# A change to a kernel

A Trainium2 kernel in Tile for eight cores. Each change is traced through the code before it is run; then its result is given, and at the end why.

## The inputs

From the reference program:

~~~python
D_MODEL = 1024
BATCH = 1
SEQ = 1024
DEPTH = 2
N_A = DEPTH // 2
N_B = DEPTH - N_A
MEM_LEN = 256
MEM_HEADS = 4
MEM_DH = D_MODEL // (2 * MEM_HEADS)
MEM_WIDTH = MEM_HEADS * MEM_DH
GLA_HEADS = 4
GLA_DV = D_MODEL // (2 * GLA_HEADS)
GLA_DK = GLA_DV // 2
GLA_QK = GLA_HEADS * GLA_DK
GLA_V = GLA_HEADS * GLA_DV
GLA_RANK = 16
GLA_TAU = 16.0
GLA_CHUNK = 64
NSA_HEADS = 8
NSA_GROUPS = 2
NSA_HPG = NSA_HEADS // NSA_GROUPS
NSA_DH = D_MODEL // (2 * NSA_HEADS)
NSA_WIDTH = NSA_HEADS * NSA_DH
KV_WIDTH = NSA_GROUPS * NSA_DH
CMP_BLOCK = 32
CMP_STRIDE = 16
CMP_HIDDEN = 256
SEL_BLOCK = 64
SEL_TOPN = 16
WINDOW = 512
Q_BLOCK = 128
FFN_DIM = ((8 * D_MODEL // 3 + 127) // 128) * 128
CONV_WIDTH = 3
EPS = 1e-6
A_PROJ = 2 * GLA_QK + 2 * GLA_V + GLA_RANK + MEM_WIDTH
B_PROJ = NSA_WIDTH + 3 * NSA_HEADS + MEM_WIDTH
SHARED_KV_PROJ = 6 * KV_WIDTH
kernel_name = 'yoco_gla_nsa_hybrid'
F32 = jnp.float32
~~~

The reference program's inputs, by name, type and shape, before any split over the cores:

~~~text
x: bfloat16 [1, 1024, 1024]
mem: bfloat16 [1, 256, 1024]
g_mix: bfloat16 [2, 1024]
g_ffn: bfloat16 [2, 1024]
g_mem: bfloat16 [2, 1024]
w_mem_kv: bfloat16 [2, 1024, 1024]
w_up: bfloat16 [2, 1024, 5632]
conv_w: bfloat16 [2, 3, 2816]
conv_b: bfloat16 [2, 2816]
w_down: bfloat16 [2, 2816, 1024]
a_w_in: bfloat16 [1, 1024, 2064]
a_w_alpha: bfloat16 [1, 16, 256]
a_b_alpha: bfloat16 [1, 256]
a_g_head: bfloat16 [1, 128]
a_w_out: bfloat16 [1, 1024, 1024]
g_kv: bfloat16 [1024]
w_kv: bfloat16 [1024, 768]
pe_k: bfloat16 [32, 64]
pe_v: bfloat16 [32, 64]
w_ck1: bfloat16 [2048, 256]
w_ck2: bfloat16 [256, 64]
w_cv1: bfloat16 [2048, 256]
w_cv2: bfloat16 [256, 64]
b_w_in: bfloat16 [1, 1024, 1048]
b_w_out: bfloat16 [1, 1024, 1024]
g_final: bfloat16 [1024]
~~~

## The kernel

This version passes the check below. Parts that the changes do not touch are left out, as marked.

~~~python
import math
import numpy as np
import ml_dtypes
import concourse.bass as bass
from concourse import mybir
BF = mybir.dt.bfloat16
HF = mybir.dt.float16
F32 = mybir.dt.float32
I32 = mybir.dt.int32
U16 = mybir.dt.uint16
ACT = mybir.ActivationFunctionType
ALU = mybir.AluOpType
# ... lines 13 to 31 left out
def _tables():
# ... lines 33 to 49 left out
    t["gmask"] = np.ascontiguousarray(np.tile(gm[:, None, :], (1, 4, 1))).reshape(128, 512)
    small = np.zeros((128, 16), np.float32)
# ... lines 52 to 57 left out
    ka = np.zeros((3, 35, 1024), np.float32)
    for b in range(3):
        pos = tt if b < 2 else np.concatenate([end, np.zeros(960, int)])
        ka[b, 0] = 64 * (pos // 64)
        ka[b, 1] = pos % 64
# ... lines 63 to 73 left out
def kernel(tc, ins, outs):
    nc = tc.nc
    tab = {k: nc.inline_tensor(v, name="tb_" + k) for k, v in _tables().items()}
    pid = nc.sync.partition_id()
    hh = pid // 2
    grp = pid // 4
    vpid = nc.vector.partition_id()
    vown = vpid % 2
    voth = 1 - vown
    vgrp = vpid // 4
    out = outs[0]
    MT = [(0, 128), (128, 128), (256, 96)]
    with (
        tc.sbuf_pool(name="const", bufs=1) as cp,
        tc.sbuf_pool(name="wts", bufs=1) as wp,
        tc.sbuf_pool(name="big", bufs=1) as bp,
# ... lines 90 to 97 stand in the diff
            return (eng or nc.sync).dma_start(out=dst, in_=src)
        def ctile(key, shape, dt=BF, tag=None):
            return cp.tile(shape, dt, name="c_" + key, tag=tag or "c_" + key)
        nc.scalar.preload_act_table_set("natural_log_exp_and_others")
        ident = ctile("ident", [128, 128])
        grow = ctile("grow", [16, 128])
        vecA = ctile("vecA", [36, 128])
        nc.gpsimd.memset(vecA[:], 0.0)
# ... lines 106 to 133 stand in the diff
        wM = [big(f"wM{l}", [128, 8, 192], dt=BF) for l in range(2)]
        def load_wm(l):
            src = ins["w_mem_kv"][l].rearrange("(k p) c -> p k c", p=128)
            load(wM[l][:, :, 0:128], src[:, :, bass.ds(hh * 128, 128)])
            load(wM[l][:, :, 128:192], src[:, :, bass.ds(pid * 64 + 512, 64)])
        load_wm(0)
        gmask = ctile("gmask", [128, 512], mybir.dt.uint8)
        load(gmask[:], tab["gmask"][:])
        vec = ctile("vec", [80, 128])
        nc.gpsimd.memset(vec[:], 0.0)
        load(vec[67:68, 0:64], ins["a_g_head"][:])
        wO = []
        for l, nm in ((0, "a_w_out"), (1, "b_w_out")):
            t = wp.tile([128, 8, 128], BF, name=f"wO{l}")
            wO.append(t)
        def load_wo(l, nm):
            src = ins[nm][0]
# ... lines 151 to 155 left out
        load(vec[24:26, :], ins["g_ffn"][:, bass.ds(pid * 128, 128)])
        load(vec[68:69, :], ins["g_final"].rearrange("(o c) -> o c", o=1))
        for mt, (o, m) in enumerate(MT):
            load(vec[26 + mt * 6:32 + mt * 6, 0:m], ins["conv_w"][:, :, o:o + m].rearrange("l j p -> (l j) p"))
            load(vec[44 + mt * 2:46 + mt * 2, 0:m], ins["conv_b"][:, o:o + m])
        load_wm(1)
        load(vec[16:24, :], ins["g_kv"].rearrange("(k p) -> k p", p=128))
        identh = cp.tile([128, 128], HF, name="identh")
        nc.vector.tensor_copy(identh[:], ident[:])
        ones = ctile("ones", [128, 128])
        nc.gpsimd.memset(ones[:], 1.0)
        scanm = ctile("scanm", [128, 512], F32, "t0")
        nc.gpsimd.memset(scanm[:], 1.0)
        nc.gpsimd.memset(scanm[:].rearrange("p (c t) -> p c t", t=64)[:, :, 0:1], 0.0)
        halfc = cp.tile([128, 8], F32, name="halfc")
        nc.gpsimd.memset(halfc[:], -0.5)
# ... lines 172 to 179 stand in the diff
            nc.gpsimd.memset(t[:], 0.0)
            attb.append(t)
        u2 = []
        for H in range(2):
            t = cp.tile([128, 512], HF, name=f"u2_{H}")
            nc.gpsimd.memset(t[96:128, :], 0.0)
            u2.append(t)
        Vp = cp.tile([128, 8, 2, 65], HF, name="Vp")
        nc.gpsimd.memset(Vp[:], 1.0)
        vcp = cp.tile([64, 65], HF, name="vcp")
        nc.gpsimd.memset(vcp[:], 1.0)
        nc.gpsimd.memset(vcp[:, 0:64], 0.0)
        kp_s = cp.tile([99, 1024], HF, name="kp_s")
        kp_w = cp.tile([99, 1024], HF, name="kp_w")
        kp_c = cp.tile([99, 64], HF, name="kp_c")
        nc.gpsimd.memset(kp_c[0:64, :], 0.0)
        qp = cp.tile([99, 1024], HF, name="qp")
        gmixf = ctile("gmixf", [128, 16], F32)
# ... lines 198 to 213 left out
        balf, nbalf, gheadf, gfin = vecAf[:, 32:33], vecAf[:, 33:34], vecf[0:64, 67:68], vecf[:, 68:69]
        def after(insts, ref):
            for t in insts:
                tc.add_manual_dep(t.ins, ref.ins.name, mybir.DependencyInfo(mybir.DependencyClass.Sync, mybir.DependencyReason.DATA))
        def load_ffn(l, ref=None):
            wu = wp.tile([128, 8, 704], BF, name=f"wu{l}", tag="wu")
            src = ins["w_up"][l].rearrange("(k p) c -> p k c", p=128)
# ... lines 221 to 236 left out
        def rsqrt(dst, ms, scale, n):
# ... lines 238 to 243 left out
            for it in range(3):
                nc.vector.tensor_tensor(t, y, y, ALU.mult)
                nc.vector.tensor_tensor(t, t, hv, ALU.mult)
                nc.vector.scalar_tensor_tensor(dst if it == 2 else y, t, 1.5, y, ALU.add, ALU.mult)
        def rsqrt_act(dst, ms, n):
            v = kp.tile([128, 8], F32, name="rsa")
            nc.scalar.activation(v[:, 0:n], ms, ACT.Ln, scale=1.0 / 1024, bias=bln[:, 1:2])
            nc.scalar.activation(dst, v[:, 0:n], ACT.Exp, scale=-0.5)
        def sbc_from(s4):
            hl = kp.tile([128, 2, 4], BF, name="s_hl")
            nc.vector.tensor_copy(hl[:, 0, :], s4[:])
            nc.vector.tensor_tensor(hl[:, 1, :], s4[:], hl[:, 0, :], ALU.subtract)
            ps = psum("ps_sbc")
            for i in range(4):
                for e in range(2):
                    nc.tensor.matmul(ps[:, i * 128:(i + 1) * 128], lhsT=hl[:, e, i:i + 1].broadcast_to([128, 128]), rhs=ident[:], start=e == 0, stop=e == 1)
            sb = kp.tile([128, 512], F32, name="sbc", bufs=3)
            nc.scalar.copy(sb[:], ps[:])
# ... lines 262 to 267 stand in the diff
                junk = kp.tile([128, 1024], BF, name="junk", tag="f", bufs=8)
# ... lines 269 to 293 stand in the diff
            for i in range(2):
# ... lines 295 to 301 stand in the diff
            st = kp.tile([128, 1], F32, name="st0")
            junk = kp.tile([128, 1024], BF, name="junk2", tag="f", bufs=8)
            nc.scalar.activation(junk[:], xw[:], ACT.Square, accum_out=st[:])
            sg = kp.tile([128, 8, 1], F32, name="sg0")
            gather(sg[:], st[:], "c0")
            rsqrt_act(s_all[:], sg[:].rearrange("p r o -> p (r o)"), 8)
        def x_norm(H):
# ... lines 309 to 315 stand in the diff
                ps = psum("ps_xT", HF, 1024)
                for k2 in range(2):
                    k = kk * 2 + k2
                    for i in range(4):
# ... lines 320 to 329 stand in the diff
                nc.tensor.matmul(ps[0:m, :], lhsT=W[:, k, c0:c0 + m], rhs=xg[:, k, 0:512], start=k == 0, stop=k == 7)
        def mem_p1(mqT, mkT):
            nm = kp.tile([128, 4], F32, name="nm_m")
            for j in range(2):
                ps = psum("ps_ms")
                for i in range(2):
                    q = j * 2 + i
                    nc.tensor.matmul(ps[:, i * 256:(i + 1) * 256], lhsT=mqT[:, q * 128:(q + 1) * 128], rhs=mkT[:], start=True, stop=True)
                nc.vector.tensor_reduce(nm[:, 2 * j:2 * j + 2], ps[:].rearrange("p (i m) -> p i m", i=2), AX.X, ALU.max, negate=True)
            nmb = kp.tile([128, 4], BF, name="nmb_m")
            nc.vector.tensor_copy(nmb[:], nm[:])
            return nmb
        def mem_p2(mqT, mkT, nmb):
            psr = psum("ps_mr")
            for q in range(4):
                nc.tensor.matmul(psr[0:1, q * 128:(q + 1) * 128], lhsT=nmb[:, q:q + 1], rhs=ident[:], start=True, stop=True)
            nmr = kp.tile([1, 512], BF, name="nmr_m", tag="h", bufs=19)
            nc.scalar.copy(nmr[:], psr[0:1, :])
            pt = kp.tile([128, 2, 512], HF, name="pt_m", tag="f", bufs=8)
            for i in range(2):
                ps = psum("ps_mst")
                nc.tensor.matmul(ps[:], lhsT=mkT[:, i * 128:(i + 1) * 128], rhs=mqT[:], start=True, stop=False)
                nc.tensor.matmul(ps[:], lhsT=ones[0:1, :], rhs=nmr[:], start=False, stop=True)
                nc.scalar.activation(pt[:, i, :], ps[:], ACT.Exp, scale=128 ** -0.5)
            return pt
        def mem_p3(pt, mv):
            ps = psum("ps_mo")
            pv = ps[:, 0:260].rearrange("p (q d) -> p q d", q=4)
            for q in range(4):
                for i in range(2):
                    nc.tensor.matmul(pv[:, q, :], lhsT=pt[:, i, q * 128:(q + 1) * 128], rhs=mv[:, i, :], start=i == 0, stop=i == 1)
            rc = kp.tile([128, 4, 1], F32, name="rc_m")
            nc.vector.reciprocal(rc[:], pv[:, :, 64:65])
            ob = kp.tile([128, 4, 64], HF, name="ob_m")
            nc.vector.tensor_tensor(ob[:], pv[:, :, 0:64], rc[:].broadcast_to([128, 4, 64]), ALU.mult)
            return ob
        def mem_t(ob, ps):
            for q in range(4):
                nc.tensor.matmul(ps[64:128, q * 128:(q + 1) * 128], lhsT=ob[:, q, :], rhs=identh[:], start=True, stop=True)
        def gather(dst, src, stream):
            with tc.collective(replica_groups=G8, shared_outs=[dst], sems=1, stream=stream) as cc:
                (recv,) = cc.sems
                inc = cc.remote_dma_broadcast_einops(dst, src, remote_sem=recv, repeat="R p f -> S p R f")
                cc.wait_inc(recv, inc, acquire=[dst])
        class Sent:
            pass
        def send_x(ps, gcol, nm, H):
# ... lines 377 to 382 left out
            h.xw = kp.tile([128, 520], U16, name="xb", bufs=3)
# ... lines 384 to 390 left out
        def put_stat(h, dst, n):
            ps = psum("ps_st")
            for i in range(n // 128):
                nc.tensor.matmul(ps[:, i:i + 1], lhsT=h.sq[:, i * 128:(i + 1) * 128], rhs=ones[:, 0:1], start=True, stop=True)
            nc.vector.tensor_copy(dst.bitcast(F32), ps[:, 0:n // 128])
        def send_stat(h):
            put_stat(h, h.xw[:, 512:520], 512)
            h.xr = big(f"xg_{h.nm}{h.H}", [128, 8, 520], "xg", 3, U16)
            h.xg = h.xr[:].bitcast(HF)
            gather(h.xr[:], h.xw[:], f"x{h.H}")
        def recv_stat(fg, n):
            k = n // 128
            ms = kp.tile([128, 4], F32, name="msx")
            nc.vector.tensor_reduce(ms[:, 0:k], fg[:, :, n:n + 2 * k].bitcast(F32).rearrange("p r i -> p i r"), AX.X, ALU.add)
            s4 = kp.tile([128, 4], F32, name="s4x", bufs=4)
            rsqrt(s4[:, 0:k], ms[:, 0:k], 1.0 / 1024, k)
            return s4
        def scales(h):
            h.s4 = recv_stat(h.xr, 512)
# ... lines 410 to 539 stand in the diff
                ps = psum("ps_xo", BF, 1024)
                for i in range(4):
                    nc.tensor.transpose(ps[:, i * 128:(i + 1) * 128], xo[:, H * 4 + i, :], ident[:])
                t = kp.tile([128, 512], F32, name=f"xc{H}", tag="xc", bufs=4)
                nc.scalar.copy(t[:], ps[:, 0:512])
# ... lines 545 to 553 left out
        def out_proj(l, H):
            g = vecf[:, 24 + l:25 + l]
            ps = add_proj([(wO[l][:, k, :], omgs[l, H][:, k, :]) for k in range(8)], f"op{l}")
            return send_x(ps, g, f"f{l}", H)
        halo = {}
        refs = {}
# ... lines 560 to 623 left out
        def down(l, H, W, mid=None, c0=0, n=512):
# ... lines 625 to 627 left out
        L1 = {}
        def l1_loads():
# ... lines 630 to 641 left out
            wc1 = cp.tile([128, 32, 64], BF, name="wc1", tag="t2")
# ... lines 643 to 646 left out
            load(wc2[64:128], ins["w_cv2"].rearrange("(r p) d -> p r d", p=64))
            pe = kp.tile([32, 128], BF, name="pe", bufs=1)
            load(pe[:, 0:64], ins["pe_k"][:])
            load(pe[:, 64:128], ins["pe_v"][:])
            for pos, idx in ((0, 2), (64, 4), (128, 0), (192, 1), (256, 3), (320, 5)):
                load(wB[:, :, pos:pos + 64], wkv[:, :, bass.ds(grp * 64 + idx * 128, 64)])
            bwin = ins["b_w_in"][0].rearrange("(k p) c -> p k c", p=128)
            load(wB[:, :, 384:387], bwin[:, :, bass.ds(pid * 3 + 512, 3)])
            load(wB[:, :, 392:456], bwin[:, :, bass.ds(pid * 64, 64)])
            load(wB[:, :, 456:584], bwin[:, :, bass.ds(hh * 128 + 536, 128)])
            load_wo(1, "b_w_out")
            L1.update(wB=wB, masks=masks, cmask=cmask, cmaskT=cmaskT, wc1=wc1, wc2=wc2, pe=pe)
        def fold(k, ref):
            wB = L1["wB"]
            L1["wBh"] = wBh = wB[:].bitcast(HF)
            with tc.issue_after(ref.ins):
                nc.vector.tensor_scalar(wBh[:, k, 0:384], wB[:, k, 0:384], vecf[:, 16 + k:17 + k], None, ALU.mult)
# ... lines 664 to 683 stand in the diff
            xg = h.xg
            cs = slice(H * 512, H * 512 + 512)
            om = kp.tile([128, 512], HF, name="om")
            ps_kc = psum("ps_kcvc")
            proj(ps_kc, wB, 128, 128, xg)
            ps = psum("ps_ksw")
            proj(ps, wB, 0, 128, xg)
            ps_q = psum("ps_q")
# ... lines 692 to 704 stand in the diff
            for b in range(2):
                r0 = 64 * b
                ps = psum("ps_hid")
# ... lines 708 to 714 stand in the diff
            nc.vector.tensor_tensor(g1[:], g1[:], hb[:], ALU.mult)
            nc.scalar.activation(g1[:], g1[:], ACT.Tanh, scale=math.sqrt(2.0 / math.pi))
            hs = kp.tile([128, 32], HF, name="hs")
            nc.vector.scalar_tensor_tensor(hs[:], g1[:], 1.0, hb[:], ALU.add, ALU.mult)
            hg = kp.tile([128, 8, 32], HF, name="hg")
            gather(hg[:], hs[:], f"h{H}")
            yield
            gl = kp.tile([128, 4, 3], F32, name="gl")
            for i2 in range(2):
                ps = psum("ps_vv")
                pv = ps[:, 0:264].rearrange("p (i c) -> p i c", i=2)
                for i in range(2):
                    tt = i2 * 2 + i
                    for k in range(8):
                        nc.tensor.matmul(pv[:, i, 0:131], lhsT=xg[:, k, tt * 128:(tt + 1) * 128], rhs=wB[:, k, 256:387], start=k == 0, stop=k == 7)
                kt0 = H * 4 + i2 * 2
                sc = s4[:, i2 * 2:i2 * 2 + 2].unsqueeze(2)
# ... lines 732 to 739 left out
            mqT = kp.tile([128, 512], HF, name="mqT", tag="h", bufs=19)
# ... lines 741 to 744 left out
            for qq in range(4):
                qi = H * 4 + qq
# ... lines 747 to 785 left out
            for qq in range(4):
                qi = H * 4 + qq
# ... lines 788 to 793 left out
            nmb = kp.tile([128, 4, 3], BF, name="nmb")
# ... lines 795 to 833 left out
            for q2 in range(2):
                ps = psum("ps_pv")
                pv = ps[:, 0:390].rearrange("p (q b d) -> p q b d", q=2, b=3)
                for q1_ in range(2):
                    qq = q2 * 2 + q1_
                    qi = H * 4 + qq
# ... lines 840 to 846 left out
                wg = kp.tile([128, 2, 3], F32, name="wg")
# ... lines 848 to 850 left out
                ob = kp.tile([128, 2, 3, 64], HF, name="ob")
# ... lines 852 to 857 left out
            omg = big(f"omg1_{H}", [128, 8, 512], "u", 6)
# ... lines 859 to 862 left out
        def fin_mm(H, c0, n, mid=None):
# ... lines 864 to 873 left out
        def fin_out(h):
            H, c0, n = h.H, h.c0, h.n
            k = n // 128
            ob = kp.tile([128, 520], U16, name="xb", bufs=3)
# ... lines 878 to 880 left out
            nc.vector.tensor_copy(ob[:, 0:n].bitcast(HF), ps[:, 0:n])
            put_stat(h, ob[:, n:n + 2 * k], n)
            fg = big(f"fg{H}{c0}", [128, 8, n + 2 * k], "u", 6, U16)
            fgh = fg[:].bitcast(HF)
            gather(fg[:], ob[:, 0:n + 2 * k], f"fin{H}{c0}")
            ms = kp.tile([128, 4], F32, name="msx")
            nc.vector.tensor_reduce(ms[:, 0:k], fg[:, :, n:n + 2 * k].bitcast(F32).rearrange("p r i -> p i r"), AX.X, ALU.add)
            s4 = kp.tile([128, 4], F32, name="s4x", bufs=4)
            rsqrt_act(s4[:, 0:k], ms[:, 0:k], k)
            fo = big(f"fo{H}{c0}", [128, k, 1024], "xg", 3, BF)
            dst = out[0, H * 512 + c0:H * 512 + c0 + n, :].rearrange("(i p) d -> p i d", p=128)
            for i in range(k):
                o_ = fo[:, i, :].rearrange("p (r f) -> p r f", r=8)
                nc.vector.tensor_scalar(o_, fgh[:, :, i * 128:(i + 1) * 128], s4[:, i:i + 1], None, ALU.mult)
                (nc.sync if i % 2 == 0 else nc.scalar).dma_start(out=dst[:, i], in_=fo[:, i, :])
        def run(g, n=1):
# ... lines 897 to 963 stand in the diff
        fold(2, refs["a", 0, 0, 1])
        l1_prep()
        run(up0)
        fold(3, refs["a", 0, 0, 2])
        run(up0)
        fold(4, refs["a", 0, 0, 2])
        up1 = ffn_up(0, 1, f1, W0)
        run(up1, 3)
        fold(5, refs["a", 0, 1, 0])
        fold(6, refs["a", 0, 1, 0])
        run(up1)
        fold(7, refs["a", 0, 1, 1])
        h0 = send_x(down(0, 0, W0), None, "l1", 0)
        run(up1)
        send_stat(h0)
        run(up1)
        n0 = nsa(0, h0)
# ... lines 981 to 999 left out
        f0 = out_proj(1, 0)
# ... lines 1001 to 1005 left out
        up0 = ffn_up(1, 0, f0, W1)
# ... lines 1007 to 1010 left out
        f1 = out_proj(1, 1)
# ... lines 1012 to 1023 left out
~~~

## The check

Each version is built for the chip and then run in the instruction-level simulator with its race detector on. The run must end, and the outputs must be finite and agree with the reference within bounds. A version can fail by a data race, a semaphore race, a deadlock, NaN or inf, wrong values, a read of memory that it has not written, or a refusal by the build. The simulator fills memory that was never written with NaN and refuses most reads of bytes that still belong to an earlier tile. Tile gives a tile its slot at its first write; tiles of one tag take their slots in the order in which the code first writes them, while other ready work may be reordered; a deadlock over slots is found when the kernel is built.

## Change 1, to the kernel above

~~~diff
--- before.py
+++ after.py
@@ -90,8 +90,13 @@
         tc.sbuf_pool(name="work", bufs=2) as kp,
         tc.psum_pool(name="psum", bufs=8) as pp,
     ):
-        def psum(name, dt=F32, n=512):
-            return pp.tile([128, n], dt, name=name, tag="ps")
+        turn = [0]
+        split = [True]
+        def psum(name, dt=F32, n=512, held=False):
+            if not split[0]:
+                turn[0] += 1
+                held = turn[0] % 4 == 0
+            return pp.tile([128, n], dt, name=name, tag="pl" if held else "ps", bufs=2 if held else 6)
         def big(name, shape, tag="u", bufs=6, dt=HF):
             return bp.tile(shape, dt, name=name, tag=tag, bufs=bufs)
         def load(dst, src, eng=None):
@@ -106,28 +111,28 @@
         xt = [big(f"xt{H}", [128, 4, 1024], dt=BF) for H in range(2)]
         xr = ins["x"][0].rearrange("(h i p) d -> h p i d", h=2, p=128)
         xw = kp.tile([128, 1024], BF, name="xw", tag="f", bufs=8)
+        awin = ins["a_w_in"][0].rearrange("(k p) c -> p k c", p=128)
+        wA = wp.tile([128, 8, 464], BF, name="wA")
+        walpha = ctile("walpha", [16, 128])
+        small = ctile("small", [128, 16], F32)
+        load(xw[:], ins["x"][0, bass.ds(pid * 128, 128), :])
+        load(xt[0][:, 0:2, :], xr[0][:, 0:2, :])
+        load(xt[0][:, 2:4, :], xr[0][:, 2:4, :])
         load(ident[:], tab["ident"][:], nc.scalar)
-        load(xw[:], ins["x"][0, bass.ds(pid * 128, 128), :])
-        for i2 in range(2):
-            load(xt[0][:, 2 * i2:2 * i2 + 2, :], xr[0][:, 2 * i2:2 * i2 + 2, :], nc.scalar)
-        load(grow[:], ins["g_mix"].rearrange("l (k p) -> (l k) p", p=128))
-        walpha = ctile("walpha", [16, 128])
-        wA = wp.tile([128, 8, 464], BF, name="wA")
-        awin = ins["a_w_in"][0].rearrange("(k p) c -> p k c", p=128)
+        load(grow[:], ins["g_mix"].rearrange("l (k p) -> (l k) p", p=128), nc.scalar)
         load(wA[:, :, 320:336], awin[:, :, 1536:1552])
         load(wA[:, :, 256:320], awin[:, :, bass.ds(pid * 64 + 1024, 64)])
         load(wA[:, :, 0:64], awin[:, :, bass.ds(hh * 64, 64)])
         load(wA[:, :, 64:128], awin[:, :, bass.ds(hh * 64 + 256, 64)])
+        load(xt[1][:, 0:2, :], xr[1][:, 0:2, :])
+        load(xt[1][:, 2:4, :], xr[1][:, 2:4, :])
         load(walpha[:, 0:64], ins["a_w_alpha"][0])
         load(walpha[:, 64:128], ins["a_w_alpha"][0])
         load(vecA[32:33, 0:64], ins["a_b_alpha"][:])
         load(vecA[32:33, 64:128], ins["a_b_alpha"][:])
         load(vecA[0:16, :], ins["g_mem"].rearrange("l (k p) -> (l k) p", p=128))
-        small = ctile("small", [128, 16], F32)
         load(small[:], tab["small"][:])
         load(wA[:, :, 128:256], awin[:, :, bass.ds(hh * 128 + 512, 128)])
-        for i2 in range(2):
-            load(xt[1][:, 2 * i2:2 * i2 + 2, :], xr[1][:, 2 * i2:2 * i2 + 2, :])
         memt = big("memt", [128, 2, 1024], dt=BF)
         load(memt[:], ins["mem"][0].rearrange("(i p) d -> p i d", p=128))
         load(wA[:, :, 336:464], awin[:, :, bass.ds(hh * 128 + 1552, 128)])
@@ -172,8 +177,9 @@
         bln = cp.tile([128, 2], F32, name="bln")
         nc.gpsimd.memset(bln[:, 0:1], 1.0)
         nc.gpsimd.memset(bln[:, 1:2], EPS)
-        Sst = cp.tile([64, 9, 128], F32, name="Sst", tag="t2")
-        nc.gpsimd.memset(Sst[:, 0, :], 0.0)
+        Sc = cp.tile([64, 2, 1024], HF, name="Sc", tag="t2")
+        wz = kp.tile([128, 512], BF, name="wz", tag="h", bufs=19)
+        nc.vector.memset(wz[:], 0.0)
         attb = []
         for H in range(2):
             t = cp.tile([128, 512], HF, name=f"attn{H}", tag=f"t{3 + H}")
@@ -262,6 +268,10 @@
             return sb
         memT = big("memT", [128, 8, 256])
         memn = big("memn", [128, 2, 1024])
+        def warm(n):
+            ps = psum("ps_warm")
+            for _ in range(n):
+                nc.tensor.matmul(ps[:], lhsT=wz[:, 0:128], rhs=wz[:], start=True, stop=True)
         def mem_stat():
             mss = kp.tile([128, 2], F32, name="mss")
             for i in range(2):
@@ -269,25 +279,30 @@
                 nc.scalar.activation(junk[:], memt[:, i, :], ACT.Square, accum_out=mss[:, i:i + 1])
             msc = cp.tile([128, 2], F32, name="msc")
             rsqrt_act(msc[:], mss[:], 2)
+            return msc
+        def mem_norm(msc):
             for i in range(2):
-                nc.gpsimd.tensor_scalar(memn[:, i, :], memt[:, i, :], msc[:, i:i + 1], 1.0, ALU.mult, ALU.mult)
+                nc.vector.tensor_scalar(memn[:, i, :], memt[:, i, :], msc[:, i:i + 1], None, ALU.mult)
         def mem_prep():
             for i in range(2):
                 ps = psum("ps_mt", HF, 1024)
                 for k in range(8):
                     nc.tensor.transpose(ps[:, k * 128:(k + 1) * 128], memn[:, i, k * 128:(k + 1) * 128], identh[:])
-                nc.scalar.copy(memT[:, :, i * 128:(i + 1) * 128], ps[:].rearrange("p (k t) -> p k t", k=8))
+                (nc.scalar.copy if i == 0 else nc.vector.tensor_copy)(memT[:, :, i * 128:(i + 1) * 128], ps[:].rearrange("p (k t) -> p k t", k=8))
         def mem_fold(l):
             wg = wM[l][:].bitcast(HF)
             for k in range(8):
                 nc.gpsimd.tensor_scalar(wg[:, k, :], wM[l][:, k, :], vecAf[:, l * 8 + k:l * 8 + k + 1], 1.0, ALU.mult, ALU.mult)
-        def mem_kv(l):
+        def mem_k(l):
             wg = wM[l][:].bitcast(HF)
             ps = psum("ps_mk")
             for k in range(8):
                 nc.tensor.matmul(ps[:, 0:256], lhsT=wg[:, k, 0:128], rhs=memT[:, k, :], start=k == 0, stop=k == 7)
             mkT = cp.tile([128, 256], HF, name=f"mkT{l}")
             nc.vector.tensor_copy(mkT[:], ps[:, 0:256])
+            return mkT
+        def mem_v(l):
+            wg = wM[l][:].bitcast(HF)
             mv = cp.tile([128, 2, 65], HF, name=f"mv{l}")
             nc.vector.memset(mv[:], 1.0)
             ps = psum("ps_mv")
@@ -295,7 +310,7 @@
                 for k in range(8):
                     nc.tensor.matmul(ps[:, i * 64:(i + 1) * 64], lhsT=memT[:, k, i * 128:(i + 1) * 128], rhs=wg[:, k, 128:192], start=k == 0, stop=k == 7)
             nc.vector.tensor_copy(mv[:, :, 0:64], ps[:, 0:128].rearrange("p (i c) -> p i c", i=2))
-            return mkT, mv
+            return mv
         xg0 = []
         s_all = cp.tile([128, 8], F32, name="s_all")
         def x_stat():
@@ -309,7 +324,7 @@
             xn = xt[H][:].bitcast(HF)
             for i in range(4):
                 nc.vector.tensor_scalar(xn[:, i, :], xt[H][:, i, :], s_all[:, H * 4 + i:H * 4 + i + 1], None, ALU.mult)
-        def x_prep(H):
+        def x_prep(H, on_act):
             xn = xt[H][:].bitcast(HF)
             xg = big(f"xg0_{H}", [128, 8, 512], "xg", 3)
             for kk in range(4):
@@ -320,10 +335,11 @@
                         nc.tensor.transpose(ps[:, k2 * 512 + i * 128:k2 * 512 + (i + 1) * 128], xn[:, i, k * 128:(k + 1) * 128], identh[:])
                 for k2 in range(2):
                     k = kk * 2 + k2
-                    if k2 == 0:
-                        nc.vector.tensor_scalar(xg[:, k, :], ps[:, 0:512], gmixf[:, k:k + 1], None, ALU.mult)
+                    src = ps[:, k2 * 512:(k2 + 1) * 512]
+                    if k in on_act:
+                        nc.scalar.activation(xg[:, k, :], src, ACT.Copy, scale=gmixf[:, k:k + 1])
                     else:
-                        nc.scalar.activation(xg[:, k, :], ps[:, 512:1024], ACT.Copy, scale=gmixf[:, k:k + 1])
+                        nc.vector.tensor_scalar(xg[:, k, :], src, gmixf[:, k:k + 1], None, ALU.mult)
             xg0.append(xg)
         def proj(ps, W, c0, m, xg):
             for k in range(8):
@@ -410,130 +426,140 @@
             h.sbc = sbc_from(h.s4)
         omgs = {}
         mk = {}
-        def gla(H):
-            xg = xg0[H]
-            om = kp.tile([128, 512], HF, name="om")
-            ps_r = psum("ps_r")
-            proj(ps_r, wA, 256, 80, xg)
-            alr = kp.tile([16, 512], HF, name="alr", tag="h", bufs=19)
-            nc.scalar.copy(alr[:], ps_r[64:80, :])
-            rT = kp.tile([64, 512], HF, name="rT", tag="h", bufs=19)
-            nc.scalar.copy(rT[:], ps_r[0:64, :])
-            yield 1
-            ps_qk = psum("ps_qk")
-            proj(ps_qk, wA, 0, 128, xg)
-            yield 2
-            ps_z = psum("ps_z")
-            nc.tensor.matmul(ps_z[:], lhsT=walpha[:], rhs=alr[:], start=True, stop=True)
-            ab = kp.tile([128, 512], F32, name="ab", tag="f", bufs=8)
-            nc.scalar.activation(ab[:], ps_z[:], ACT.Abs, bias=balf)
-            mn = kp.tile([128, 512], F32, name="mn", tag="f", bufs=8)
-            nc.scalar.activation(mn[:], ps_z[:], ACT.Relu, scale=-1.0, bias=nbalf)
-            nc.scalar.activation(ab[:], ab[:], ACT.Exp, scale=-1.0)
-            nc.scalar.activation(ab[:], ab[:], ACT.Ln, bias=bln[:, 0:1])
-            yield 3
-            nc.vector.tensor_tensor(mn[:], mn[:], ab[:], ALU.add)
-            b = kp.tile([128, 512], F32, name="bcs", tag="f", bufs=8)
-            nc.vector.tensor_tensor_scan(b[:], scanm[:], mn[:], 0.0, ALU.mult, ALU.subtract)
-            b3 = b[:].rearrange("p (c t) -> p c t", t=64)
-            bm = kp.tile([128, 512], F32, name="bm", tag="f", bufs=8)
-            nc.vector.tensor_tensor(bm[:].rearrange("p (c t) -> p c t", t=64), b3, b3[:, :, 31:32].broadcast_to([128, 8, 64]), ALU.subtract)
-            E = kp.tile([128, 512], F32, name="E", tag="f", bufs=8)
-            nc.scalar.activation(E[:], bm[:], ACT.Exp, scale=small[:, 0:1], bias=small[:, 1:2])
-            lm = kp.tile([64, 8, 1], F32, name="lm")
-            nc.vector.tensor_tensor(lm[:], b3[0:64, :, 63:64], b3[0:64, :, 31:32], ALU.subtract)
-            Fk = kp.tile([64, 8, 1], F32, name="Fk")
-            nc.scalar.activation(Fk[:], lm[:], ACT.Exp, scale=1.0 / 16)
-            Mq = kp.tile([64, 8, 1], F32, name="Mq")
-            nc.scalar.activation(Mq[:], b3[0:64, :, 31:32], ACT.Exp, scale=1.0 / 16)
-            Dc = kp.tile([64, 8, 1], F32, name="Dc")
-            nc.scalar.activation(Dc[:], b3[0:64, :, 63:64], ACT.Exp, scale=1.0 / 16)
-            yield 4
-            ps_v = psum("ps_v")
-            for i in range(4):
-                for k in range(8):
-                    nc.tensor.matmul(ps_v[:, i * 128:(i + 1) * 128], lhsT=xg[:, k, i * 128:(i + 1) * 128], rhs=wA[:, k, 128:256], start=k == 0, stop=k == 7)
-            yield 5
-            vt = kp.tile([128, 4, 128], HF, name="vt", tag="h", bufs=19)
-            pv4 = ps_v[:].rearrange("p (i s e) -> p i s e", i=4, s=2)
-            nc.vector.tensor_copy(vt[:, :, 0:64], pv4[:, :, bass.ds(vown, 1), :].rearrange("p i o e -> p i (o e)"))
-            nc.vector.tensor_copy(vt[:, :, 64:128], pv4[:, :, bass.ds(voth, 1), :].rearrange("p i o e -> p i (o e)"))
-            yield 6
-            qt = kp.tile([64, 512], BF, name="qt", tag="h", bufs=19)
-            kt = kp.tile([64, 512], BF, name="kt", tag="h", bufs=19)
-            kh = kp.tile([64, 512], BF, name="kh", tag="h", bufs=19)
-            qi = kp.tile([64, 512], BF, name="qi", tag="h", bufs=19)
-            nc.vector.tensor_tensor(kt[:], ps_qk[64:128, :], E[64:128, :], ALU.mult)
-            nc.vector.tensor_tensor(kh[:].rearrange("p (c t) -> p c t", t=64), kt[:].rearrange("p (c t) -> p c t", t=64), Fk[:].broadcast_to([64, 8, 64]), ALU.mult)
-            nc.vector.tensor_tensor(qt[:], ps_qk[0:64, :], E[0:64, :], ALU.mult)
-            nc.gpsimd.tensor_tensor(qi[:].rearrange("p (c t) -> p c t", t=64), qt[:].rearrange("p (c t) -> p c t", t=64), Mq[:].broadcast_to([64, 8, 64]), ALU.mult)
-            yield 7
-            ps_q = psum("ps_mq")
-            proj(ps_q, wA, 336, 128, xg)
-            mqT = kp.tile([128, 512], HF, name="mqT", tag="h", bufs=19)
-            nc.scalar.copy(mqT[:], ps_q[:])
-            sg = kp.tile([64, 512], F32, name="sgr", tag="f", bufs=8)
-            nc.vector.tensor_scalar(sg[:], rT[:], -80.0, None, ALU.max)
-            nc.scalar.activation(sg[:], sg[:], ACT.Exp, scale=-1.0)
-            nc.scalar.activation(sg[:], sg[:], ACT.Ln, bias=bln[0:64, 0:1])
-            yield 8
-            ps_kt = psum("ps_kt", BF, 1024)
-            for i in range(4):
-                nc.tensor.transpose(ps_kt[:, i * 64:(i + 1) * 64], kh[:, i * 128:(i + 1) * 128], ident[0:64, 0:64])
-            kht = kp.tile([128, 4, 64], BF, name="kht")
-            nc.scalar.copy(kht[:], ps_kt[:, 0:256].rearrange("p (i d) -> p i d", i=4))
-            ps_a = psum("ps_a")
-            for i in range(4):
-                nc.tensor.matmul(ps_a[:, i * 128:(i + 1) * 128], lhsT=kt[:, i * 128:(i + 1) * 128], rhs=qt[:, i * 128:(i + 1) * 128], start=True, stop=True)
-            nc.vector.copy_predicated(attb[H][:], gmask[:], ps_a[:])
-            yield 9
-            kvs = [psum(f"ps_kv{j}") for j in range(2)]
-            for i in range(4):
-                for j in range(2):
-                    nc.tensor.matmul(kvs[j][0:64, i * 128:(i + 1) * 128], lhsT=kht[64 * j:64 * j + 64, i, :], rhs=vt[64 * j:64 * j + 64, i, :], start=True, stop=True)
-            Sb = kp.tile([64, 8, 128], HF, name="Sb", bufs=1)
-            if H == 1:
-                nc.scalar.copy(Sb[:, 0, :], Sst[:, 8, :])
-            for c in range(8):
-                src = 8 if (H == 1 and c == 0) else c
-                i, j = c // 2, c % 2
-                nc.vector.scalar_tensor_tensor(Sst[:, c + 1, :], Sst[:, src, :], Dc[:, c, :], kvs[j][0:64, i * 128:(i + 1) * 128], ALU.mult, ALU.add)
-            if H == 0:
-                nc.scalar.copy(Sb[:, 0:4, :], Sst[:, 0:4, :])
-            else:
-                nc.scalar.copy(Sb[:, 1:4, :], Sst[:, 1:4, :])
-            nc.scalar.copy(Sb[:, 4:8, :], Sst[:, 4:8, :])
-            yield 10
-            nmb = mem_p1(mqT, mk[0][0])
-            yield 11
-            pt = mem_p2(mqT, mk[0][0], nmb)
-            yield 12
-            ps_o = psum("ps_o")
-            for i in range(4):
-                nc.tensor.matmul(ps_o[:, i * 128:(i + 1) * 128], lhsT=vt[:, i, :], rhs=attb[H][:, i * 128:(i + 1) * 128], start=True, stop=False)
-                for j in range(2):
-                    c = 2 * i + j
-                    nc.tensor.matmul(ps_o[:, c * 64:(c + 1) * 64], lhsT=Sb[:, c, :], rhs=qi[:, c * 64:(c + 1) * 64], start=False, stop=j == 1)
-            osq = kp.tile([128, 512], BF, name="osq", tag="h", bufs=19)
-            nc.scalar.activation(osq[:], ps_o[:], ACT.Square)
-            og = kp.tile([64, 512], F32, name="og", tag="f", bufs=8)
-            nc.vector.scalar_tensor_tensor(og[:], ps_o[0:64, :], gheadf, rT[:], ALU.mult, ALU.mult)
-            yield 13
-            ob = mem_p3(pt, mk[0][1])
-            yield 14
-            ps_n = psum("ps_n")
-            nc.tensor.matmul(ps_n[0:64, :], lhsT=ones[:, 0:64], rhs=osq[:], start=True, stop=True)
-            rs = kp.tile([64, 512], F32, name="rs", tag="f", bufs=8)
-            nc.scalar.activation(rs[:], ps_n[0:64, :], ACT.Ln, scale=1.0 / 128, bias=bln[0:64, 1:2])
-            nc.vector.scalar_tensor_tensor(rs[:], rs[:], 0.5, sg[:], ALU.mult, ALU.add)
-            nc.scalar.activation(rs[:], rs[:], ACT.Exp, scale=-1.0)
-            ps_m = psum("ps_mT")
-            mem_t(ob, ps_m)
-            nc.scalar.copy(om[64:128, :], ps_m[64:128, :])
-            nc.vector.tensor_tensor(om[0:64, :], og[:], rs[:], ALU.mult)
-            omg = big(f"omg0_{H}", [128, 8, 512], "u", 6)
-            gather(omg[:], om[:], f"o{H}")
-            omgs[0, H] = omg
+        class Gla:
+            def __init__(self, H):
+                self.H, self.xg = H, xg0[H]
+                self.om = kp.tile([128, 512], HF, name="om")
+            def r(self):
+                ps_r = psum("ps_r")
+                proj(ps_r, wA, 256, 80, self.xg)
+                self.alr = kp.tile([16, 512], HF, name="alr", tag="h", bufs=19)
+                nc.scalar.copy(self.alr[:], ps_r[64:80, :])
+                self.rT = kp.tile([64, 512], HF, name="rT", tag="h", bufs=19)
+                nc.scalar.copy(self.rT[:], ps_r[0:64, :])
+            def qk(self):
+                self.ps_qk = psum("ps_qk", held=True)
+                proj(self.ps_qk, wA, 0, 128, self.xg)
+            def z(self):
+                ps_z = psum("ps_z")
+                nc.tensor.matmul(ps_z[:], lhsT=walpha[:], rhs=self.alr[:], start=True, stop=True)
+                ab = kp.tile([128, 512], F32, name="ab", tag="f", bufs=8)
+                nc.scalar.activation(ab[:], ps_z[:], ACT.Abs, bias=balf)
+                mn = kp.tile([128, 512], F32, name="mn", tag="f", bufs=8)
+                nc.scalar.activation(mn[:], ps_z[:], ACT.Relu, scale=-1.0, bias=nbalf)
+                nc.scalar.activation(ab[:], ab[:], ACT.Exp, scale=-1.0)
+                nc.scalar.activation(ab[:], ab[:], ACT.Ln, bias=bln[:, 0:1])
+                self.mn, self.ab = mn, ab
+            def dec(self):
+                mn = self.mn
+                nc.vector.tensor_tensor(mn[:], mn[:], self.ab[:], ALU.add)
+                b = kp.tile([128, 512], F32, name="bcs", tag="f", bufs=8)
+                nc.vector.tensor_tensor_scan(b[:], scanm[:], mn[:], 0.0, ALU.mult, ALU.subtract)
+                self.b3 = b3 = b[:].rearrange("p (c t) -> p c t", t=64)
+                self.bm = bm = kp.tile([128, 512], F32, name="bm", tag="f", bufs=8)
+                nc.vector.tensor_tensor(bm[:].rearrange("p (c t) -> p c t", t=64), b3, b3[:, :, 31:32].broadcast_to([128, 8, 64]), ALU.subtract)
+                self.lm = lm = kp.tile([64, 8, 1], F32, name="lm")
+                nc.vector.tensor_tensor(lm[:], b3[0:64, :, 63:64], b3[0:64, :, 31:32], ALU.subtract)
+            def ex(self):
+                b3 = self.b3
+                self.E = kp.tile([128, 512], F32, name="E", tag="f", bufs=8)
+                nc.scalar.activation(self.E[:], self.bm[:], ACT.Exp, scale=small[:, 0:1], bias=small[:, 1:2])
+                self.Fk = kp.tile([64, 8, 1], F32, name="Fk")
+                nc.scalar.activation(self.Fk[:], self.lm[:], ACT.Exp, scale=1.0 / 16)
+                self.Mq = kp.tile([64, 8, 1], F32, name="Mq")
+                nc.scalar.activation(self.Mq[:], b3[0:64, :, 31:32], ACT.Exp, scale=1.0 / 16)
+                self.Dc = kp.tile([64, 8, 1], F32, name="Dc")
+                nc.scalar.activation(self.Dc[:], b3[0:64, :, 63:64], ACT.Exp, scale=1.0 / 16)
+                self.Dz = kp.tile([64, 512], F32, name="Dz", tag="f", bufs=8)
+                d3 = self.Dz[:].rearrange("p (e c) -> p e c", c=8)
+                nc.gpsimd.tensor_copy(d3, self.Dc[:].rearrange("p c o -> p o c").broadcast_to([64, 64, 8]))
+                nc.gpsimd.memset(d3[:, :, 0:1], 0.0)
+            def v(self):
+                self.ps_v = ps_v = psum("ps_v")
+                for i in range(4):
+                    for k in range(8):
+                        nc.tensor.matmul(ps_v[:, i * 128:(i + 1) * 128], lhsT=self.xg[:, k, i * 128:(i + 1) * 128], rhs=wA[:, k, 128:256], start=k == 0, stop=k == 7)
+            def vt_(self):
+                self.vt = vt = kp.tile([128, 4, 128], HF, name="vt", tag="h", bufs=19)
+                pv4 = self.ps_v[:].rearrange("p (i s e) -> p i s e", i=4, s=2)
+                nc.vector.tensor_copy(vt[:, :, 0:64], pv4[:, :, bass.ds(vown, 1), :].rearrange("p i o e -> p i (o e)"))
+                nc.vector.tensor_copy(vt[:, :, 64:128], pv4[:, :, bass.ds(voth, 1), :].rearrange("p i o e -> p i (o e)"))
+            def kq(self):
+                self.qt, self.kt, self.kh, self.qi = (kp.tile([64, 512], BF, name=n_, tag="h", bufs=19) for n_ in ("qt", "kt", "kh", "qi"))
+                c3 = lambda a: a[:].rearrange("p (c t) -> p c t", t=64)
+                E, ps_qk = self.E, self.ps_qk
+                nc.vector.tensor_tensor(self.kt[:], ps_qk[64:128, :], E[64:128, :], ALU.mult)
+                nc.vector.tensor_tensor(self.qt[:], ps_qk[0:64, :], E[0:64, :], ALU.mult)
+                nc.vector.tensor_tensor(c3(self.kh), c3(self.kt), self.Fk[:].broadcast_to([64, 8, 64]), ALU.mult)
+                nc.gpsimd.tensor_tensor(c3(self.qi), c3(self.qt), self.Mq[:].broadcast_to([64, 8, 64]), ALU.mult)
+            def mq(self):
+                ps_q = psum("ps_mq")
+                proj(ps_q, wA, 336, 128, self.xg)
+                self.mqT = kp.tile([128, 512], HF, name="mqT", tag="h", bufs=19)
+                nc.scalar.copy(self.mqT[:], ps_q[:])
+            def sig(self):
+                self.sg = sg = kp.tile([64, 512], F32, name="sgr", tag="f", bufs=8)
+                nc.vector.tensor_scalar(sg[:], self.rT[:], -80.0, None, ALU.max)
+                nc.scalar.activation(sg[:], sg[:], ACT.Exp, scale=-1.0)
+                nc.scalar.activation(sg[:], sg[:], ACT.Ln, bias=bln[0:64, 0:1])
+            def ka(self):
+                ps_kt = psum("ps_kt", BF, 1024)
+                for i in range(4):
+                    nc.tensor.transpose(ps_kt[:, i * 64:(i + 1) * 64], self.kh[:, i * 128:(i + 1) * 128], ident[0:64, 0:64])
+                self.kht = kp.tile([128, 4, 64], BF, name="kht")
+                nc.scalar.copy(self.kht[:], ps_kt[:, 0:256].rearrange("p (i d) -> p i d", i=4))
+                ps_a = psum("ps_a")
+                for i in range(4):
+                    nc.tensor.matmul(ps_a[:, i * 128:(i + 1) * 128], lhsT=self.kt[:, i * 128:(i + 1) * 128], rhs=self.qt[:, i * 128:(i + 1) * 128], start=True, stop=True)
+                nc.vector.copy_predicated(attb[self.H][:], gmask[:], ps_a[:])
+            def kv(self):
+                for eh in range(2):
+                    ps = psum(f"ps_kv{eh}", held=True)
+                    p3 = ps[0:64, :].rearrange("p (e c) -> p e c", c=8)
+                    for c in range(8):
+                        i, j = c // 2, c % 2
+                        nc.tensor.matmul(p3[:, :, c], lhsT=self.kht[64 * j:64 * j + 64, i, :], rhs=self.vt[64 * j:64 * j + 64, i, eh * 64:(eh + 1) * 64], start=True, stop=True)
+                    if self.H == 1:
+                        prev = Sc[:, 0, :].rearrange("p (e c) -> p e c", c=8)[:, eh * 64:(eh + 1) * 64, 7]
+                        nc.vector.scalar_tensor_tensor(p3[:, :, 0], prev, self.Dc[:, 0, :], p3[:, :, 0], ALU.mult, ALU.add)
+                    nc.vector.tensor_tensor_scan(Sc[:, self.H, eh * 512:(eh + 1) * 512], self.Dz[:], ps[0:64, :], 0.0, ALU.mult, ALU.add)
+            def ms(self):
+                self.nmb = mem_p1(self.mqT, mk[0][0])
+            def p2(self):
+                self.pt = mem_p2(self.mqT, mk[0][0], self.nmb)
+            def o(self):
+                H = self.H
+                ps_o = psum("ps_o")
+                S = [Sc[:, h, :].rearrange("p (e c) -> p e c", c=8) for h in range(2)]
+                for i in range(4):
+                    nc.tensor.matmul(ps_o[:, i * 128:(i + 1) * 128], lhsT=self.vt[:, i, :], rhs=attb[H][:, i * 128:(i + 1) * 128], start=True, stop=False)
+                    for j in range(2):
+                        c = 2 * i + j
+                        if H == 0 and c == 0:
+                            continue
+                        st = S[H][:, :, c - 1] if c else S[0][:, :, 7]
+                        nc.tensor.matmul(ps_o[:, c * 64:(c + 1) * 64], lhsT=st, rhs=self.qi[:, c * 64:(c + 1) * 64], start=False, stop=j == 1)
+                self.osq = osq = kp.tile([128, 512], BF, name="osq", tag="h", bufs=19)
+                nc.scalar.activation(osq[:], ps_o[:], ACT.Square)
+                self.og = kp.tile([64, 512], F32, name="og", tag="f", bufs=8)
+                nc.vector.scalar_tensor_tensor(self.og[:], ps_o[0:64, :], gheadf, self.rT[:], ALU.mult, ALU.mult)
+            def p3(self):
+                self.ob = mem_p3(self.pt, mk[0][1])
+            def n(self):
+                ps_n = psum("ps_n")
+                nc.tensor.matmul(ps_n[0:64, :], lhsT=ones[:, 0:64], rhs=self.osq[:], start=True, stop=True)
+                self.rs = rs = kp.tile([64, 512], F32, name="rs", tag="f", bufs=8)
+                nc.scalar.activation(rs[:], ps_n[0:64, :], ACT.Ln, scale=1.0 / 128, bias=bln[0:64, 1:2])
+                nc.vector.scalar_tensor_tensor(rs[:], rs[:], 0.5, self.sg[:], ALU.mult, ALU.add)
+                nc.scalar.activation(rs[:], rs[:], ACT.Exp, scale=-1.0)
+            def fin(self):
+                ps_m = psum("ps_mT")
+                mem_t(self.ob, ps_m)
+                nc.scalar.copy(self.om[64:128, :], ps_m[64:128, :])
+                nc.vector.tensor_tensor(self.om[0:64, :], self.og[:], self.rs[:], ALU.mult)
+                omg = big(f"omg0_{self.H}", [128, 8, 512], "u", 6)
+                gather(omg[:], self.om[:], f"o{self.H}")
+                omgs[0, self.H] = omg
         xcur = []
         def x_own():
             for H in range(2):
@@ -664,20 +690,11 @@
                 nc.vector.tensor_scalar(wBh[:, k, 384:387], wB[:, k, 384:387], gmixf[:, 8 + k:9 + k], None, ALU.mult)
                 nc.vector.tensor_scalar(wBh[:, k, 392:584], wB[:, k, 392:584], gmixf[:, 8 + k:9 + k], None, ALU.mult)
         def l1_prep():
-            wc1 = L1["wc1"]
             ps = psum("ps_pe", BF, 1024)
             nc.tensor.transpose(ps[:, 0:32], L1["pe"][:], ident[0:32, 0:32])
-            peT = cp.tile([128, 32], BF, name="peT")
-            nc.scalar.copy(peT[:], ps[:, 0:32])
-            pebias = cp.tile([128, 1], F32, name="pebias")
-            for b in range(2):
-                r0 = 64 * b
-                ps = psum("ps_peb")
-                for j in range(32):
-                    nc.tensor.matmul(ps[r0:r0 + 64, 0:1], lhsT=wc1[r0:r0 + 64, j, :], rhs=peT[r0:r0 + 64, j:j + 1], start=j == 0, stop=j == 31)
-                nc.vector.tensor_copy(pebias[r0:r0 + 64, :], ps[r0:r0 + 64, 0:1])
-            L1["pebias"] = pebias
-            L1["kcvc"] = cp.tile([128, 1024], HF, name="kcvc", tag="t0")
+            L1["kcvc"] = cp.tile([128, 1056], HF, name="kcvc", tag="t0")
+            nc.scalar.copy(L1["kcvc"][:, 0:32], ps[:, 0:32])
+            L1["pebias"] = cp.tile([128, 1], F32, name="pebias")
         def nsa(H, h):
             wB, wc1, wc2, masks, cmask, cmaskT, pebias = (L1[k] for k in ("wBh", "wc1", "wc2", "masks", "cmask", "cmaskT", "pebias"))
             kcvc = L1["kcvc"]
@@ -692,13 +709,13 @@
             proj(ps_q, wB, 392, 64, xg)
             scales(h)
             sbc, s4 = h.sbc, h.s4
-            refs["kc", H] = nc.vector.tensor_tensor(kcvc[:, cs], ps_kc[:], sbc[:], ALU.mult)
+            refs["kc", H] = nc.vector.tensor_tensor(kcvc[:, 32 + H * 512:544 + H * 512], ps_kc[:], sbc[:], ALU.mult)
             nc.vector.scalar_tensor_tensor(qp[0:64, cs], ps_q[0:64, :], 0.125, sbc[0:64, :], ALU.mult, ALU.mult)
             nc.vector.tensor_tensor(kp_s[0:64, cs], ps[0:64, :], sbc[0:64, :], ALU.mult)
             nc.vector.tensor_tensor(kp_w[0:64, cs], ps[64:128, :], sbc[64:128, :], ALU.mult)
             yield
             kc3 = kcvc[:].rearrange("p (n s) -> p s n", s=16)
-            n0, nn = (0, 31) if H == 0 else (31, 32)
+            n0, nn, f0 = (0, 33, 2) if H == 0 else (33, 32, 0)
             hb = kp.tile([128, 32], F32, name="hb")
             if H == 0:
                 nc.vector.memset(hb[:], 0.0)
@@ -708,7 +725,9 @@
                 for j in range(32):
                     sh = j // 16
                     nc.tensor.matmul(ps[r0:r0 + 64, 0:nn], lhsT=wc1[r0:r0 + 64, j, :], rhs=kc3[r0:r0 + 64, j % 16, n0 + sh:n0 + sh + nn], start=j == 0, stop=j == 31)
-                nc.vector.tensor_scalar(hb[r0:r0 + 64, 0:nn], ps[r0:r0 + 64, 0:nn], pebias[r0:r0 + 64, :], None, ALU.add)
+                if H == 0:
+                    nc.vector.tensor_copy(pebias[r0:r0 + 64, :], ps[r0:r0 + 64, 0:1])
+                nc.vector.tensor_scalar(hb[r0:r0 + 64, 0:nn - f0], ps[r0:r0 + 64, f0:nn], pebias[r0:r0 + 64, :], None, ALU.add)
             g1 = kp.tile([128, 32], F32, name="g1")
             nc.vector.tensor_tensor(g1[:], hb[:], hb[:], ALU.mult)
             nc.vector.tensor_scalar(g1[:], g1[:], 0.044715, 1.0, ALU.mult, ALU.add)
@@ -897,67 +916,74 @@
             for _ in range(n):
                 next(g, None)
         EN = mybir.EngineType
-        g = [None, None]
-        def upto(H, k):
-            for y in g[H]:
-                if y == k:
-                    return
         with tc.manual_schedule(engines={EN.PE, EN.DVE, EN.Activation}):
+            warm(11)
+            x_stat()
             gmix_prep()
-            x_stat()
             x_norm(0)
-            x_prep(0)
-            g[0] = gla(0)
-            upto(0, 2)
+            x_prep(0, (1, 3, 5, 7))
+            A = Gla(0)
+            A.r()
+            x_norm(1)
+            A.qk()
             vecA_prep()
-            upto(0, 3)
-            x_norm(1)
-            upto(0, 5)
-            upto(0, 6)
-            x_prep(1)
-            g[1] = gla(1)
-            upto(0, 7)
-            upto(1, 1)
-            upto(1, 2)
-            upto(1, 3)
-            mem_stat()
-            upto(0, 8)
-            upto(1, 4)
+            A.z()
+            x_prep(1, (5, 7))
+            B = Gla(1)
+            msc = mem_stat()
+            A.dec()
+            A.ex()
+            A.v()
+            B.r()
+            A.vt_()
             mem_fold(0)
-            upto(0, 9)
-            upto(1, 5)
+            B.qk()
+            A.kq()
+            mem_norm(msc)
+            B.z()
+            A.ka()
+            B.v()
+            A.kv()
             mem_prep()
-            upto(0, 10)
-            upto(1, 6)
-            upto(1, 7)
-            mk[0] = mem_kv(0)
-            upto(0, 11)
-            upto(1, 8)
-            upto(1, 9)
+            B.dec()
+            B.ex()
+            A.mq()
+            A.sig()
+            B.vt_()
+            B.mq()
+            mk[0] = (mem_k(0), mem_v(0))
+            B.kq()
+            A.ms()
+            B.ka()
             vec_prep()
-            upto(0, 12)
-            upto(1, 10)
-            upto(0, 13)
-            upto(0, 14)
-            upto(1, 11)
-            upto(0, 15)
-            upto(1, 12)
+            A.o()
+            B.kv()
+            A.p2()
+            B.sig()
+            B.ms()
+            A.n()
+            A.p3()
+            B.p2()
+            A.fin()
+            B.o()
             x_own()
-            upto(1, 13)
             W0 = load_ffn(0)
             W0 = W0 + (build_dg(0, nc.gpsimd),)
             l1_loads()
             mem_fold(1)
-            mk[1] = mem_kv(1)
-            upto(1, 14)
-            upto(1, 15)
+            B.n()
+            B.p3()
+            B.fin()
             f0 = out_proj(0, 0)
+            mkT1 = mem_k(1)
             send_stat(f0)
+            mk[1] = (mkT1, mem_v(1))
+            f1 = out_proj(0, 1)
+        split[0] = False
         up0 = ffn_up(0, 0, f0, W0)
-        run(up0, 2)
-        f1 = out_proj(0, 1)
         run(up0)
         send_stat(f1)
+        run(up0, 2)
         fold(0, refs["a", 0, 0, 0])
         run(up0)
         fold(1, refs["a", 0, 0, 1])
~~~

### Trace

1. The hunks in order.
 - `psum` gets two tags: "ps" with 6 buffers and "pl" with 2. After `split[0] = False`, every fourth tile goes to "pl".
 - The loads are reordered, and some tiles are declared earlier.
 - `Sst` (F32) becomes `Sc = cp.tile([64, 2, 1024], HF, ... tag="t2")`. `wz` is new, in tag "h".
 - `warm` is new. `mem_norm` is split off and moved to VectorE. `mem_kv` is split into `mem_k` and `mem_v`. `x_prep` takes `on_act`.
 - The generator `gla` becomes class `Gla`. Its state recurrence becomes one scan per half of e, with new `Dz` (tag "f") and a new PSUM layout.
 - `l1_prep` and `nsa`: `kcvc` grows to 1056 columns, its first 32 holding pe. `pebias` now comes out of the hidden matmul.
 - The driver order is new, and `f1 = out_proj(0, 1)` moves ahead of `ffn_up`.

2. PSUM space. A `[128, 512]` F32 tile or a `[128, 1024]` HF tile is 2048 bytes, one bank. 6 + 2 = 8 banks, which fits exactly.

3. Can "pl" deadlock in the first part? The order of held tiles is A.qk, B.qk, A.kv eh=0, A.kv eh=1, B.kv eh=0, B.kv eh=1. `A.kq()` reads the first tile before `A.kv()`, so one slot is free while B.qk keeps the other until `B.kq()`. A.kv eh=0 takes the free slot; its scan is its last reader; eh=1 takes the slot after that. Slots come from a free pool, not a fixed rotation, so eh=1 need not wait for B.qk. The scan follows A.kq on VectorE and needs only `Dz` and the matmuls. No cycle.

4. The "f" tag, 8 slots. A.z has `ab`, `mn`; then A.dec has `bcs`, `bm`; A.ex has `E`, `Dz`. `mn` and `ab` die in dec, `bm` and `bcs` in ex. Late in the order `sgr`, `og`, `pt`, `rs` of A stand with `sgr`, `pt` of B: six. That fits. In "h", `wz` dies after `warm(11)`, and about seven long-lived tiles per H stay below 19.

5. Do the scan values match the old recurrence? Columns are e*8 + c. `d3` holds Dc[c] for each e, and `nc.gpsimd.memset(d3[:, :, 0:1], 0.0)` restarts at c=0.
 - H=0: state at c=0 is kv0, at c=1 Dc[1]*kv0 + kv1, at c=7 the full sum. The old `Sst[:, c + 1]` is the same.
 - H=1: `prev` is Sc[:, 0] at c=7, times Dc[0], added to column 0 before the scan. The same again.
 - In `o`, `S[H][:, :, c - 1]` is the state before chunk c. H=1, c=0 takes `S[0][:, :, 7]`; H=0, c=0 is skipped where the old state was zero. The values agree.

6. Operands of the scan and of the in-place add. The scan reads `Dz` in SBUF and `ps` in PSUM: one PSUM tensor input. The in-place add reads `prev` from SBUF and one PSUM tensor, and writes F32 to PSUM. These are legal. `Dz` is written by GpSimd from SBUF `Dc`, not PSUM, and Tile's dependency on it orders the memset after the copy.

7. The matmuls of `kv`. The old lines were `kvs = [psum(f"ps_kv{j}") for j in range(2)]` and `kvs[j][0:64, ...]`: the bank was chosen by j, the row half of `kht` and `vt`. The new lines allocate `ps = psum(f"ps_kv{eh}", held=True)` and loop `for c in range(8)` with `i, j = c // 2, c % 2`, writing `p3[:, :, c]`.
 - c=0: j=0, operands at partitions 0 to 63, output partitions 0 to 63, columns 0, 8, ..., 504.
 - c=1: j=1, operands at partitions 64 to 127, output partitions 0 to 63 of the same bank, columns 1, 9, ..., 505.
 - c=4: j=0 again; c=7: j=1, columns 7, 15, ..., 511.
 So consecutive matmuls alternate between row tile 0 and row tile 64 with one column range, and all eight write one bank in quadrants 0 and 1.

8. Question: does anything order c=0's writes before c=1's? Both are TensorE instructions. The Trainium skill's PSUM page states that different row tiles may not access one PSUM bank at the same time, that the chip does not restrict it, and that software must synchronise them. Measured, two writes from different row tiles of one tiling mode into one bank × quadrant raise `PSUM_COLLISION` or give silently wrong sums. Disjoint columns do not help, because the rule is by bank × quadrant. Tile gives two TensorE instructions queue order only, which its notes call enough except across row tiles.

9. Could queue order still close it? The Trainium skill's TensorE page says matmuls start and complete in program order, but also that matmuls on different row groups run concurrently, starting about 4 ns apart. In-order completion is not separation in time. Between c=0 and c=1 there is no other instruction, no wait and no VectorE reader: the first reader is the add or scan after all eight. Nothing closes the suspicion. It occurs four times: A and B, each with eh=0 and eh=1.

10. Is the shape also in neighbouring lines? `ps_hid` has one PSUM tile per b, so rows 0 to 63 and 64 to 127 go to different tiles. In `ps_o` the 64-row matmuls all start at row 0, and mix only with full 128-row matmuls, a different tiling mode. `mem_p2` adds a one-row matmul at row 0 after a 128-row one. Two halves of one mode meeting in one bank is new in `kv`.

11. `start=True` on each of the eight clears the bank's bits but not its data, and nothing accumulates afterwards. Values would survive if the matmuls were apart.

12. `kcvc`: 1056 / 16 = 66 groups. H=0 reads groups 0 to 33, that is columns 0 to 543, all written by the pe copy and `kcvc[:, 32:544]`. Column 0 of the result is the pe sum, columns 2 to 32 are the old 0 to 30, and `hb` gets 31. H=1 reads groups 33 to 65, ending at column 1055. `pebias` is written before its first read. This closes.

13. Tag reuse. `wc1` in "t2" is first written in `l1_loads`, after `B.o` reads `Sc`; `kcvc` in "t0" comes after both `dec` reads of `scanm`. `memT` stays until `mem_v(1)`, `memt` has gone by `mem_prep` and `memn` goes after it, so the six "u" slots suffice.

14. After `split[0] = False`, three "pl" tiles would have to be live at once to block. The bodies of `ffn_up` and `down` are left out, so that count cannot be formed. `up0` still makes three steps before `fold(0)`.

15. Weighing: the state arithmetic, the slots and the shifted `kcvc` hold up. The fault is step 7: matmuls of row tiles 0 and 64 alternate in one PSUM bank and quadrant with nothing between them, already in `A.kv`. It lies on every schedule and precedes any effect on values, so the forecast is a PSUM bank conflict reported as a data race.

Verdict before the run: it fails with a data race (chance of passing: 22 in 100).

### Result

The version failed with a data race.

~~~text
concourse.bass_interp.WorkerRaceCondition: Worker process crashed during simulation: 1 (exit code 1), 2 (exit code 1), 3 (exit code 1), 4 (exit code 1), 5 (exit code 1), 6 (exit code 1), 7 (exit code 1), 8 (exit code 1)
Worker 1 raised bass_rust.PsumBankConflict: PSUM bank conflict (core 0): PE WRITE(ps_kv0_530) and the earlier PE WRITE(ps_kv0_530) both use PSUM bank 6, partitions 0-31, and nothing orders them: the earlier instruction is PE instruction #368 and engine PE is only synchronized with PE instructions through #294. PSUM collision: two Tensor Engine matmuls from different row tiles (stationary operands at SBUF partitions 0 and 64, tiling mode 64x64) write the same PSUM bank quadrant (partitions 0-63 and 0-63) without ordering. The PE array runs different row tiles of one tiling mode concurrently; on [cut]
Prior Instruction I-531 :  PE Matmult out=[dt.float32@ps_kv0_530_set:[[512, 64], [8, 64]]] in=[dt.float16@vt_446_set:[[512, 64], [1, 64]], dt.bfloat16@kht_489_set:[[256, 64], [1, 64]]] start_tensor_calc=True stop_tensor_calc=True tile_size=(64, 64) tile_position=(0, 0) ldweights=False  layer=timed_kernel
Current Instruction I-532 :  PE Matmult out=[dt.float32@ps_kv0_530_set+1:[[512, 64], [8, 64]]] in=[dt.float16@vt_446_set+32768:[[512, 64], [1, 64]], dt.bfloat16@kht_489_set+16384:[[256, 64], [1, 64]]] start_tensor_calc=True stop_tensor_calc=True tile_size=(64, 64) tile_position=(64, 0) ldweights=False  layer=timed_kernel
Prior Instruction Traceback:
File "kernel.py", line 946, in kernel
A.kv()
File "kernel.py", line 521, in kv
nc.tensor.matmul(p3[:, :, c], lhsT=self.kht[64 * j:64 * j + 64, i, :], rhs=self.vt[64 * j:64 * j + 64, i, eh * 64:(eh + 1) * 64], start=True, stop=True)
~~~

## Trying a fix

Step 7 found this: I-531 and I-532 are `ps_kv0`'s c=0 and c=1 matmuls, at tile positions (0, 0) and (64, 0), in bank 6. All eight chunks can be put on one row tile without splitting the scan's bank. Zero-padding `kht` per chunk supplies that.

~~~diff
--- before.py
+++ after.py
@@ -507,6 +507,9 @@
                 for i in range(4):
                     nc.tensor.transpose(ps_kt[:, i * 64:(i + 1) * 64], self.kh[:, i * 128:(i + 1) * 128], ident[0:64, 0:64])
-                self.kht = kp.tile([128, 4, 64], BF, name="kht")
-                nc.scalar.copy(self.kht[:], ps_kt[:, 0:256].rearrange("p (i d) -> p i d", i=4))
+                self.kht = kp.tile([128, 8, 64], BF, name="kht")
+                nc.gpsimd.memset(self.kht[:], 0.0)
+                k4 = self.kht[:].rearrange("p (i j) d -> p i j d", j=2)
+                for j in range(2):
+                    nc.scalar.copy(k4[64 * j:64 * j + 64, :, j, :], ps_kt[64 * j:64 * j + 64, 0:256].rearrange("p (i d) -> p i d", i=4))
                 ps_a = psum("ps_a")
                 for i in range(4):
@@ -518,6 +521,5 @@
                     p3 = ps[0:64, :].rearrange("p (e c) -> p e c", c=8)
                     for c in range(8):
-                        i, j = c // 2, c % 2
-                        nc.tensor.matmul(p3[:, :, c], lhsT=self.kht[64 * j:64 * j + 64, i, :], rhs=self.vt[64 * j:64 * j + 64, i, eh * 64:(eh + 1) * 64], start=True, stop=True)
+                        nc.tensor.matmul(p3[:, :, c], lhsT=self.kht[:, c, :], rhs=self.vt[:, c // 2, eh * 64:(eh + 1) * 64], start=True, stop=True)
                     if self.H == 1:
                         prev = Sc[:, 0, :].rearrange("p (e c) -> p e c", c=8)[:, eh * 64:(eh + 1) * 64, 7]
~~~

All eight matmuls now contract 128 rows, so no two row tiles meet in the bank. The unused half of each `kht` chunk is zero and `vt` is finite, so the sums keep their values. `kht` grows by 512 bytes in each of two buffers, less than the 2048 bytes freed by `Sb`. The memset adds no tile. The remaining risk is a later fault that the first one hid, likely in the reordered or left-out parts. Chance of passing: 80 in 100.

The patched version passed the check.

The run confirms that contracting all 128 rows clears the bank conflict; the patched version was not run on a chip. The patch cures the fault: no row-64 matmul is left in `kv`. The scan and both PSUM tags stay. It gives up the 64-row matmuls and the single copy into `kht`: there are now a memset and two copies, and ScalarE waits for GpSimd. The printed lines show no other place to mend.

## Why change 1 failed

Deciding rule, from the Trainium skill's PSUM page and repeated in the message: different row tiles of one tiling mode must not write one bank × quadrant unordered, whatever the columns. Before the change `kvs[j]` gave each row half its own PSUM tile, which kept the halves in different banks.

On a chip. The hazard is real: for such writes the PSUM page measured error 1004 at four or more fp32 columns per matmul, and these have 64.

The trace in hindsight. Steps 7 to 9 decided it: eight matmuls in one bank, alternating j, with no reader between.

Step 4 is false: "Late in the order `sgr`, `og`, `pt`, `rs` of A stand with `sgr`, `pt` of B: six." These six never stand together. A's `sgr` is last read in `A.n` and A's `pt` in `A.p3`, both before `B.p2` writes B's `pt`, and B's `Dz` has died in `B.kv`. In the printed lines the highest late count is five, at `A.n`: A's `sgr`, `og`, `pt` and `rs` with B's `sgr`. Five also fits in eight slots, so the step's conclusion stands and only its count is wrong.

Step 14 rested on left-out lines. The patched version keeps the scan, `Sc`, `kcvc` and both PSUM tags, and its pass settles those doubts for the check.

To carry over. When a change regroups matmuls whose operands start at different partitions, such as 0 and 64, list the PSUM bank and quadrants each row tile writes; disjoint columns and TensorE program order do not separate two row tiles of one tiling mode.
